# Block-sum copies moved from the Pool queue to the SP queue, and the last layer norm reordered around the final down-projection rows

A Trainium2 kernel in raw Bass, reviewed for correctness before it was run.

## The reference

~~~python
import math
import jax, jax.numpy as jnp
from jax import lax
import numpy as np
D_MODEL = 1024
BATCH = 1
SEQ = 512
DEPTH = 2
CONV_CH = D_MODEL // 2
CONV_WIDTH = 31
SGU_CH = D_MODEL // 2
SGU_GROUPS = 8
SGU_GROUP_CH = SGU_CH // SGU_GROUPS
SGU_CHUNK = 128
EVEN_IN = 2 * CONV_CH + 2 * SGU_CH
ATTN_GROUPS = ((128, 1), (512, 4), (2048, 16))
N_ATTN_GROUPS = len(ATTN_GROUPS)
HEADS_PER_GROUP = 8
HEAD_DIM = 128
ATTN_WIDTH = HEADS_PER_GROUP * HEAD_DIM
ODD_IN = N_ATTN_GROUPS * 3 * ATTN_WIDTH
ATTN_BLOCK = 128
ROT_DIM = HEAD_DIM // 4
ROPE_THETA = 500000.0
FFN_HIDDEN = ((-(-8 * D_MODEL // 3) + 255) // 256) * 256
N_EVEN = (DEPTH + 1) // 2
N_ODD = DEPTH // 2
DN_ALPHA = (2.0 * DEPTH) ** 0.25
DN_BETA = (8.0 * DEPTH) ** -0.25
LN_EPS = 1e-5
kernel_name = 'hybrid_conv_sgu_dilated_attn_deepnorm'
def layer_norm(x, g, b):
    xf = x.astype(jnp.float32)
    mu = jnp.mean(xf, axis=-1, keepdims=True)
    xc = xf - mu
    var = jnp.mean(xc * xc, axis=-1, keepdims=True)
    y = xc * lax.rsqrt(var + LN_EPS)
    return (y * g.astype(jnp.float32) + b.astype(jnp.float32)).astype(x.dtype)
def partial_rope(t, positions):
    half = ROT_DIM // 2
    inv_freq = ROPE_THETA ** (-jnp.arange(0, ROT_DIM, 2, dtype=jnp.float32) / ROT_DIM)
    ang = positions.astype(jnp.float32)[..., None] * inv_freq
    cos = jnp.cos(ang)[:, :, None, :]
    sin = jnp.sin(ang)[:, :, None, :]
    tf = t.astype(jnp.float32)
    r1, r2, rest = tf[..., :half], tf[..., half:ROT_DIM], tf[..., ROT_DIM:]
    out = jnp.concatenate([r1 * cos - r2 * sin, r2 * cos + r1 * sin, rest], axis=-1)
    return out.astype(t.dtype)
def dilated_window_attention(q, k, v, dilation, steps):
    B, S, H, Dh = q.shape
    Q = ATTN_BLOCK
    L = -(-S // dilation)
    L = -(-L // Q) * Q
    nb = L // Q
    S_pad = L * dilation
    pad = ((0, 0), (0, S_pad - S), (0, 0), (0, 0))
    def to_streams(t):
        t = jnp.pad(t, pad).reshape(B, L, dilation, H, Dh)
        return t.transpose(0, 2, 3, 1, 4).reshape(B, dilation, H, nb, Q, Dh)
    def with_prev(t):
        prev = jnp.pad(t, ((0, 0), (0, 0), (0, 0), (1, 0), (0, 0), (0, 0)))[:, :, :, :-1]
        return jnp.concatenate([prev, t], axis=4)
    qs = to_streams(q)
    kb = with_prev(to_streams(k))
    vb = with_prev(to_streams(v))
    s = jnp.einsum('brhnqd,brhnkd->brhnqk', qs, kb,
                   preferred_element_type=jnp.float32) * (Dh ** -0.5)
    qi = jnp.arange(Q)[:, None]
    kj = jnp.arange(2 * Q)[None, :]
    dist = Q + qi - kj
    band = (dist >= 0) & (dist <= steps)
    has_prev = (jnp.arange(nb)[:, None, None] > 0) | (kj[None] >= Q)
    valid = band[None] & has_prev
    s = jnp.where(valid, s, -jnp.inf)
    m = jnp.max(s, axis=-1, keepdims=True)
    p = jnp.exp(s - m)
    denom = jnp.sum(p, axis=-1, keepdims=True)
    o = jnp.einsum('brhnqk,brhnkd->brhnqd', p, vb.astype(jnp.float32)) / denom
    lse = (m + jnp.log(denom))[..., 0]
    o = o.reshape(B, dilation, H, L, Dh).transpose(0, 3, 1, 2, 4).reshape(B, S_pad, H, Dh)[:, :S]
    lse = lse.reshape(B, dilation, H, L).transpose(0, 3, 1, 2).reshape(B, S_pad, H)[:, :S]
    return o, lse
def conv_sgu_mixer(x, w_in, conv_w, conv_b, conv_ln_g, conv_ln_b,
                   sgu_ln_g, sgu_ln_b, w_spatial, b_spatial, w_out):
    B, S, _ = x.shape
    h = x @ w_in
    a_val = h[..., :CONV_CH]
    a_gate = h[..., CONV_CH:2 * CONV_CH]
    z = h[..., 2 * CONV_CH:]
    a = a_val * jax.nn.sigmoid(a_gate)
    a = lax.conv_general_dilated(a, conv_w[:, None, :].astype(a.dtype), window_strides=(1,),
                                 padding=[(CONV_WIDTH - 1, 0)],
                                 dimension_numbers=('NWC', 'WIO', 'NWC'),
                                 feature_group_count=CONV_CH) + conv_b
    a = jax.nn.silu(layer_norm(a, conv_ln_g, conv_ln_b))
    z = jax.nn.gelu(z, approximate=False)
    u, v = z[..., :SGU_CH], z[..., SGU_CH:]
    v = layer_norm(v, sgu_ln_g, sgu_ln_b).reshape(B, S // SGU_CHUNK, SGU_CHUNK, SGU_GROUPS, SGU_GROUP_CH)
    causal = jnp.tril(jnp.ones((SGU_CHUNK, SGU_CHUNK), dtype=w_spatial.dtype))
    sv = jnp.einsum('hts,bnshc->bnthc', w_spatial * causal, v) + b_spatial.T[None, None, :, :, None]
    g = u * sv.reshape(B, S, SGU_CH)
    return jnp.concatenate([a, g], axis=-1) @ w_out
def dilated_attention_mixer(x, positions, w_qkv, w_out):
    B, S, _ = x.shape
    qkv = (x @ w_qkv).reshape(B, S, N_ATTN_GROUPS, 3, HEADS_PER_GROUP, HEAD_DIM)
    outs, lses = [], []
    for gi, (window, dilation) in enumerate(ATTN_GROUPS):
        q = partial_rope(qkv[:, :, gi, 0], positions)
        k = partial_rope(qkv[:, :, gi, 1], positions)
        v = qkv[:, :, gi, 2]
        o, lse = dilated_window_attention(q, k, v, dilation, window // dilation)
        outs.append(o)
        lses.append(lse)
    wts = jax.nn.softmax(jnp.stack(lses, axis=0), axis=0)
    o = jnp.sum(wts[..., None] * jnp.stack(outs, axis=0), axis=0)
    return o.reshape(B, S, ATTN_WIDTH).astype(x.dtype) @ w_out
def swiglu(x, w_gate, w_up, w_down):
    return (jax.nn.silu(x @ w_gate) * (x @ w_up)) @ w_down
def setup_inputs(seed: int = 0) -> dict:
    key = jax.random.key(seed)
    ks = jax.random.split(key, 20)
    f32 = jnp.float32
    def nrm(k, shape, scale):
        return jax.random.normal(k, shape, f32) * scale
    x = jax.random.normal(ks[0], (BATCH, SEQ, D_MODEL), f32)
    positions = jnp.broadcast_to(jnp.arange(SEQ, dtype=jnp.int32), (BATCH, SEQ))
    ev_w_in = nrm(ks[1], (N_EVEN, D_MODEL, EVEN_IN), D_MODEL ** -0.5)
    ev_conv_w = nrm(ks[2], (N_EVEN, CONV_WIDTH, CONV_CH), CONV_WIDTH ** -0.5)
    ev_conv_b = nrm(ks[3], (N_EVEN, CONV_CH), 0.02)
    ev_conv_ln_g = 1.0 + nrm(ks[4], (N_EVEN, CONV_CH), 0.05)
    ev_conv_ln_b = nrm(ks[5], (N_EVEN, CONV_CH), 0.02)
    ev_sgu_ln_g = 1.0 + nrm(ks[6], (N_EVEN, SGU_CH), 0.05)
    ev_sgu_ln_b = nrm(ks[7], (N_EVEN, SGU_CH), 0.02)
    ev_w_spatial = nrm(ks[8], (N_EVEN, SGU_GROUPS, SGU_CHUNK, SGU_CHUNK), SGU_CHUNK ** -0.5)
    ev_b_spatial = 1.0 + nrm(ks[9], (N_EVEN, SGU_GROUPS, SGU_CHUNK), 0.1)
    ev_w_out = nrm(ks[10], (N_EVEN, CONV_CH + SGU_CH, D_MODEL), DN_BETA * (CONV_CH + SGU_CH) ** -0.5)
    od_w_qkv = nrm(ks[11], (N_ODD, D_MODEL, ODD_IN), D_MODEL ** -0.5)
    od_w_out = nrm(ks[12], (N_ODD, ATTN_WIDTH, D_MODEL), DN_BETA * ATTN_WIDTH ** -0.5)
    ffn_w_gate = nrm(ks[13], (DEPTH, D_MODEL, FFN_HIDDEN), D_MODEL ** -0.5)
    ffn_w_up = nrm(ks[14], (DEPTH, D_MODEL, FFN_HIDDEN), D_MODEL ** -0.5)
    ffn_w_down = nrm(ks[15], (DEPTH, FFN_HIDDEN, D_MODEL), DN_BETA * FFN_HIDDEN ** -0.5)
    ln_g = 1.0 + nrm(ks[16], (DEPTH, 2, D_MODEL), 0.05)
    ln_b = nrm(ks[17], (DEPTH, 2, D_MODEL), 0.02)
    return {'x': x, 'positions': positions,
            'ev_w_in': ev_w_in, 'ev_conv_w': ev_conv_w, 'ev_conv_b': ev_conv_b,
            'ev_conv_ln_g': ev_conv_ln_g, 'ev_conv_ln_b': ev_conv_ln_b,
            'ev_sgu_ln_g': ev_sgu_ln_g, 'ev_sgu_ln_b': ev_sgu_ln_b,
            'ev_w_spatial': ev_w_spatial, 'ev_b_spatial': ev_b_spatial, 'ev_w_out': ev_w_out,
            'od_w_qkv': od_w_qkv, 'od_w_out': od_w_out,
            'ffn_w_gate': ffn_w_gate, 'ffn_w_up': ffn_w_up, 'ffn_w_down': ffn_w_down,
            'ln_g': ln_g, 'ln_b': ln_b}
def reference(x, positions, ev_w_in, ev_conv_w, ev_conv_b, ev_conv_ln_g, ev_conv_ln_b,
              ev_sgu_ln_g, ev_sgu_ln_b, ev_w_spatial, ev_b_spatial, ev_w_out,
              od_w_qkv, od_w_out, ffn_w_gate, ffn_w_up, ffn_w_down, ln_g, ln_b):
    for layer in range(DEPTH):
        i = layer // 2
        if layer % 2 == 0:
            h = conv_sgu_mixer(x, ev_w_in[i], ev_conv_w[i], ev_conv_b[i], ev_conv_ln_g[i], ev_conv_ln_b[i],
                               ev_sgu_ln_g[i], ev_sgu_ln_b[i], ev_w_spatial[i], ev_b_spatial[i], ev_w_out[i])
        else:
            h = dilated_attention_mixer(x, positions, od_w_qkv[i], od_w_out[i])
        x = layer_norm(DN_ALPHA * x + h, ln_g[layer, 0], ln_b[layer, 0])
        x = layer_norm(DN_ALPHA * x + swiglu(x, ffn_w_gate[layer], ffn_w_up[layer], ffn_w_down[layer]),
                       ln_g[layer, 1], ln_b[layer, 1])
    return x
_drawn_inputs = setup_inputs
def setup_inputs(seed=0):
    import zlib
    import numpy as np
    out = dict(_drawn_inputs(seed))
    spreads = {}
    factors = {'ev_conv_b': 8.0,
     'ev_conv_ln_g': 6.241,
     'ev_conv_ln_b': 25.919,
     'ev_sgu_ln_g': 8.0,
     'ev_sgu_ln_b': 43.976,
     'ev_b_spatial': 3.469}
    for name, (base, spread) in spreads.items():
        noise = np.random.default_rng([zlib.crc32(name.encode()), seed]).standard_normal(out[name].shape)
        drawn = base * np.exp(spread * noise) if base else spread * noise
        out[name] = __import__('jax').numpy.asarray(drawn.astype(out[name].dtype))
    for name, factor in factors.items():
        out[name] = (out[name] * factor).astype(out[name].dtype)
    return out
~~~

## The kernel before

This version passed the check below.

Parts that the change does not touch are left out, as marked.

~~~python
from contextlib import ExitStack
import numpy as np
import concourse.bass as bass
from concourse import mybir
F32 = mybir.dt.float32
F32R = mybir.dt.float32r
I32 = mybir.dt.int32
ACT = mybir.ActivationFunctionType
ALU = mybir.AluOpType
AXX = mybir.AxisListType.X
P = 128
D_MODEL = 1024
SEQ = 512
TILES = SEQ // P
KD = D_MODEL // P
CONV_CH = D_MODEL // 2
CONV_WIDTH = 31
PAD = CONV_WIDTH - 1
CC = CONV_CH // P
SGU_GROUPS = 8
GROUP_CH = CONV_CH // SGU_GROUPS
HEADS = 8
DH = 128
ROT = DH // 4
ROPE_THETA = 500000.0
NG = 3
DIL = 4
FFN = 2816
KF = FFN // P
ALPHA = 4.0 ** 0.25
EPS = 1e-5
SCALE = float(DH) ** -0.5
MASKED = -3.0e38
SHIFT_TILES = TILES - 1
SCALED_PARTS = 5
SLAB = 1024
RING = 4
N_IN, N_OUT, N_UP, N_DOWN, N_ATT = 16, 8, 2 * KF, KF, 72
S_IN = 0
# ... lines 40 to 42 left out
S_ATT = S_DOWN0 + N_DOWN
# ... lines 44 to 46 left out
PAIRS = KF // 2
FRONT_ROWS = 2
SUM4_SLABS = (PAIRS + 1) // 2
S_REST = S_DOWN1 + 2 * PAIRS
S_SUM4 = S_REST + FRONT_ROWS
S_ROWS = S_SUM4 + SUM4_SLABS
N_SLABS = S_ROWS + PAIRS - FRONT_ROWS
OP_SLOTS = 4
QUAD = 4
TURNS = HEADS // QUAD
QK_SLABS = QUAD * NG * 2
V_SLABS = NG * 4
TURN_SLABS = QK_SLABS + V_SLABS
BLOCKS_A = 2 * TILES - 1
BLOCKS = BLOCKS_A + 2 * TILES
PLAIN_TILES = 2
UNITS = KF - PLAIN_TILES
HALF = SEQ // 2
WARM_PRODUCTS = 10
KH = KD // 2
HT_FIRST = 3
HT_RING = 9
C_FAR, C_NEAR, C_UT, C_FREQ, C_SIGN = 0, 256, 640, 768, 769
N_CONST = 770
CONST_ROOM = 816
MT = P // DIL
TWO_PI = 2.0 * np.pi
BIG = 2048.0
PI_A = (6.25, 17.0 / 512.0)
# ... lines 76 to 80 left out
ROUND_MAGIC = 1.5 * 2.0 ** 23
PI_SAFE = 3.1415925
def constant_table():
# ... lines 84 to 95 left out
    c[:, C_FREQ] = np.tile(freq, P // half)
    c[:, C_SIGN] = np.tile(np.concatenate([np.ones(half), -np.ones(half)]), P // ROT)
    return c
def trunk(nc, x, positions, ev_w_in, ev_conv_w, ev_conv_b, ev_conv_ln_g, ev_conv_ln_b, ev_sgu_ln_g,
# ... lines 100 to 102 left out
    with ctx:
        def sb(name, shape, dt=F32, scope=ctx):
            return scope.enter_context(nc.sbuf_tensor(name, shape, dt))
        def sem(name):
            return ctx.enter_context(nc.semaphore(name))
# ... lines 108 to 130 left out
        pq = ctx.enter_context(nc.psum_tensor("pq", [P, 8, 512], F32))
# ... lines 132 to 183 left out
        with ExitStack() as s:
# ... lines 185 to 204 left out
            t_rows = nc.dram_tensor("t_rows", (2 * PAIRS + SUM4_SLABS, P, SLAB), F32, kind="Internal").ap()
            v_rows = nc.dram_tensor("v_rows", (TURNS, SEQ, QUAD * DH), F32, kind="Internal").ap()
            far_rows = nc.dram_tensor("far_rows", (TURNS, SEQ * 2 * QUAD), F32, kind="Internal").ap()
            fac_rows = nc.dram_tensor("fac_rows", (TURNS, SEQ * QUAD), F32, kind="Internal").ap()
# ... lines 209 to 350 left out
        CONV_B, CONV_G, CONV_O, SGU_G, SGU_B = (CC * CONV_WIDTH + n * CC for n in range(5))
# ... lines 352 to 385 left out
        def qk_slab(s, c=0):
            h, g = divmod(s, NG)
            return S_ATT + h // QUAD * TURN_SLABS + 2 * (h % QUAD * NG + g) + c
        def v_slab(turn, k):
            return S_ATT + turn * TURN_SLABS + QK_SLABS + k
        def scored(s):
            h, g = divmod(s, NG)
            return (far_done, 2 * h + g) if g else (near_done, h + 1)
        def quarter_copied(head, q):
            if 0 < head < QUAD:
                return pt_act, 2 + 4 * (head - 1) + q + 1
            if q % 2:
                return pt_dve, 2 * max(0, head - QUAD + 1) + q // 2 + 1
            return pt_act, (0 if head == 0 else 14 + 2 * (head - QUAD)) + q // 2 + 1
        def turned_probs(head):
            return probs[(head - 5) // 2][:, :] if head in (5, 7) else probs_t[:, :]
        def head_rows(head):
            t_hi, t_lo = (ot_hi, ot_lo) if head < QUAD else (xt_hi, xt_lo)
            return t_hi[:, head % QUAD, :], t_lo[:, head % QUAD, :]
        def quarter(q):
            return q * 512, min(512, BLOCKS * P - q * 512)
        class Link:
            def __init__(self, eng, which):
                self.eng, self.sem, self.n = eng, which, 0
            def mark(self, ins):
                ins.then_inc(self.sem, 1)
                self.n = self.n + 1
                return self.n
            def wait(self, value=None):
                self.eng.wait_ge(self.sem, self.n if value is None else value)
        def row_blocks(slab):
            if S_SUM4 <= slab < S_ROWS:
                q = slab - S_SUM4
                return ht[:, 4 * q + 1:min(4 * q + 4, KF):2, 0:HALF]
            return pair_blocks(row_pair(slab))[:, 0:4:3, :]
        def slab_width(slab):
            return SLAB // 2 if slab == S_ROWS - 1 else SLAB
        def row_pair(slab):
            return slab - S_REST if slab < S_SUM4 else slab - S_ROWS + FRONT_ROWS
        def slab_view(slab):
            def chunks(w):
                return w.rearrange("(k p) n -> p k n", p=P)
            def cols(w, c):
                return chunks(w)[:, :, c * P:(c + 1) * P]
            def square(w, k, c0):
                return chunks(w)[:, k:k + 2, c0:c0 + 512]
# ... lines 432 to 440 left out
            if slab < S_UP0:
# ... lines 442 to 444 left out
                return rows(ev_w_out[0], s - 4)
            if S_ATT <= slab < S_OUT1:
                turn, n = divmod(slab - S_ATT, TURN_SLABS)
                if n < QK_SLABS:
                    return cols(od_w_qkv[0], (n // 2 % NG * 3 + n % 2) * HEADS + turn * QUAD + n // (2 * NG))
                g, a = divmod(n - QK_SLABS, 4)
                return square(od_w_qkv[0], 2 * a, (g * 3 + 2) * HEADS * DH + turn * QUAD * DH)
            if S_DOWN0 <= slab < S_ATT:
                return rows(ffn_w_down[0], slab - S_DOWN0)
            if S_OUT1 <= slab < S_UP1:
# ... lines 455 to 463 left out
        def _(sp):
            def load_view(slab, turns, view):
# ... lines 466 to 468 left out
                if behind_units:
                    layer, j = behind_units[0]
                    sp.wait_ge(d_lo_set if j % 2 else s4_set, layer * UNITS + UNITS - 1 + j // 2)
                elif slab >= RING:
                    sp.wait_ge(w_lo_ready, plain(slab - RING) + 1 + RING * turns)
                dst = w_stage[slot][:, 0:slab_width(slab)].rearrange("p (k n) -> p k n", k=view.shape[1])
                sp.dma_start(dst, view).then_inc(w_loaded[slot], 16)
            def load(slab):
                load_view(slab, 0, slab_view(slab))
            def load_ln(e, layer, which):
                if e:
                    sp.wait_ge(x_normed, 2 * SHIFT_TILES * e)
                    sp.wait_ge(x_normed_end, 2 * e)
                if e == 2:
                    sp.wait_ge(qk_set, HEADS * NG)
                for dst, src in ((norm_g, ln_g), (norm_b, ln_b)):
                    sp.dma_start(dst[:, :], src[layer, which:which + 1, :].partition_broadcast(P)
                                 ).then_inc(ln_loaded[e], 16)
            sp.dma_start(ident[:, :], ident_in).then_inc(ident_loaded, 16)
            for i in range(TILES):
                sp.dma_start(x_res[:, i, :], x[0, i * P:(i + 1) * P, :]).then_inc(x_loaded[i], 16)
                if i == 1:
                    load(0)
            for slab in range(1, RING):
                load(slab)
            sp.dma_start(par_rows[0:CONV_WIDTH, 0:CONV_CH], ev_conv_w[0]).then_inc(par_loaded, 16)
            for n, src in enumerate((ev_conv_b, ev_conv_ln_g, ev_conv_ln_b, ev_sgu_ln_g, ev_sgu_ln_b)):
                sp.dma_start(par_rows[4 * n:4 * n + 4, CONV_CH:CONV_CH + P],
                             src[0].rearrange("(c p) -> c p", p=P)).then_inc(par_loaded, 16)
            load(RING)
            sp.dma_start(wsp_raw[:, :, :], ev_w_spatial[0].rearrange("h t s -> t h s")).then_inc(wsp_loaded, 16)
            sp.dma_start(cst[:, 0:N_CONST], const_in).then_inc(cst_loaded, 16)
            load(RING + 1)
            for half in range(2):
                rows = ev_b_spatial[0].rearrange("(c two) t -> two c t", two=2)[half:half + 1]
                sp.dma_start(b_sp[half * GROUP_CH:(half + 1) * GROUP_CH, :, :], rows.broadcast_to([GROUP_CH, CC, P])
                             ).then_inc(sgu_loaded, 16)
            for slab in range(RING + 2, RING + 4):
# ... lines 507 to 510 left out
            def load_up(first, layer):
                gate_up = [w[layer].rearrange("(k p) (s n) -> p k s n", p=P, n=P) for w in (ffn_w_gate, ffn_w_up)]
                base = layer * UNITS
                for t in range(2):
                    for j in range(RING):
                        load_view(first + RING * t + j, 0, gate_up[j % 2][:, :, 2 * t + j // 2, :])
                with sp.Fori(2, N_UP // RING) as t:
                    for j in range(RING):
                        slot = (first + j) % RING
                        sp.wait_ge(d_lo_set if j % 2 else s4_set, base + 2 * t - 3 + j // 2)
                        sp.dma_start(w_stage[slot].rearrange("p (k n) -> p k n", n=P),
                                     gate_up[j % 2][:, :, 2 * t + j // 2, :]).then_inc(w_loaded[slot], 16)
            def load_down(first, layer, e, end):
                if layer:
                    sp.wait_ge(t_four, 16 * PAIRS)
                load(first)
                load(first + 1)
                load_ln(e, layer, 1)
                for slab in range(first + 2, end):
                    load(slab)
            load_up(S_UP0, 0)
            for q in range(TILES):
                sp.dma_start(pos_i[q * ROT:(q + 1) * ROT], positions[:, q * P:(q + 1) * P].partition_broadcast(ROT)
                             ).then_inc(rot_loaded, 16)
            load_down(S_DOWN0, 0, 1, S_ATT)
            for slab in range(S_ATT, S_OUT1):
                load(slab)
            load_ln(2, 1, 0)
            for slab in range(S_OUT1, S_UP1):
                load(slab)
            load_up(S_UP1, 1)
            load_down(S_DOWN1, 1, 3, N_SLABS)
            for i in range(SHIFT_TILES):
                sp.wait_ge(x_normed, 2 * (3 * SHIFT_TILES + i + 1))
                sp.dma_start(out[0, i * P:(i + 1) * P, :], x_res[:, i, :]).then_inc(out_stored, 16)
            for half in range(2):
                cols = slice(half * 512, (half + 1) * 512)
                sp.wait_ge(x_normed_end, 2 * 3 + half + 1)
                sp.dma_start(out[0, SHIFT_TILES * P:SEQ, cols], x_res[:, SHIFT_TILES, cols]).then_inc(out_stored, 16)
            sp.wait_ge(out_stored, 16 * (TILES + 1))
        @block.gpsimd
        def _(pool):
            pool.memset(ones[:, :], 1.0 / CONV_CH).then_inc(ones_set, 1)
# ... lines 554 to 559 left out
            def add_shift(e, i):
                for half in range(2):
                    pool.wait_ge(x_scaled, SCALED_PARTS * e + min(2 * i + half + 1, SCALED_PARTS))
                    xh = x_res[:, i, half * 512:(half + 1) * 512]
                    pool.tensor_tensor(xh, xh, norm_b[:, half * 512:(half + 1) * 512], ALU.add).then_inc(x_normed, 1)
# ... lines 565 to 600 left out
                    if w == CONV_WIDTH - 1:
                        pool.wait_ge(sum_begun, c + 1)
                        pool.wait_ge(tap_added, m + 1)
                        pool.tensor_tensor(acc[:, c, :], acc[:, c, :], tap_sum[:, c, :], ALU.add
                                           ).then_inc(chunk_summed, 1)
            norm(0, S_UP0)
            def feed_forward(down, e):
                with pool.Fori(0, N_DOWN // RING) as t:
                    for j in range(RING):
                        split_low(down + j, t)
                for slab in range(down + N_DOWN // RING * RING, down + N_DOWN):
                    split_low(slab)
                norm(e, down + N_DOWN)
            def block_sums(n):
                j, step = divmod(n, 4)
                left, right = slice(0, 512), slice(512, SLAB)
                def blocks(i):
                    upper, lower = (ffn_w_down[1][(2 * i + k) * P:(2 * i + k + 1) * P, :] for k in range(2))
                    return upper, lower, t_rows[2 * i], t_rows[2 * i + 1], t_rows[2 * PAIRS + i // 2][
                        :, (i % 2) * 512:(i % 2) * 512 + 512]
                if step % 2 == 0 and j < PAIRS:
                    upper, lower, both, own, four = blocks(j)
                    twice = both.rearrange("p (a n) -> p a n", a=2)
                    if step == 0:
                        pool.dma_start(own, upper).then_inc(t_copied, 16)
                        pool.dma_start(twice, lower[:, right].unsqueeze(1).broadcast_to([P, 2, 512])).then_inc(t_copied, 16)
                        pool.dma_start(four, lower[:, left]).then_inc(t_copied, 16)
                    else:
                        pool.wait_ge(t_copied, 48 * (j + 1))
                        pool.dma_start(twice, upper[:, right].unsqueeze(1).broadcast_to([P, 2, 512]), accum_op=ALU.add
                                       ).then_inc(t_two, 16)
                        pool.dma_start(own[:, right], upper[:, left], accum_op=ALU.add).then_inc(t_two, 16)
                if step % 2 and j:
                    upper, lower, both, own, four = blocks(j - 1)
                    if step == 1:
                        pool.wait_ge(t_two, 32 * j)
                        pool.dma_start(both[:, left], upper[:, left], accum_op=ALU.add).then_inc(t_three, 16)
                    else:
                        pool.wait_ge(t_three, 16 * j)
                        pool.dma_start(four, both[:, left], accum_op=ALU.add).then_inc(t_four, 16)
            feed_forward(S_DOWN0, 1)
            sums_begun = 0
            for slab in range(S_ATT + RING, S_UP1):
                split_low(slab)
                if (slab - S_ATT) % TURN_SLABS < QK_SLABS and sums_begun < 4 * PAIRS + 4:
                    block_sums(sums_begun)
                    sums_begun += 1
            norm(2, S_UP1)
            norm(3, N_SLABS)
        @block.tensor
        def _(pe):
            def slab_ready(slab, turns=0):
                pe.wait_ge(w_lo_ready, plain(slab) + 1 + RING * turns)
            def columns(slab, bank, tiles=(0, TILES)):
                hi, lo = (w[slab % RING][:, :].rearrange("p (k n) -> p k n", n=P) for w in (w_hi, w_lo))
                def at(a):
                    if S_ATT <= slab < S_OUT1 and tiles[1] - tiles[0] < TILES:
                        return by_stream(a)[:, :, tiles[0] * MT:tiles[1] * MT]
                    return a[:, tiles[0] * P:tiles[1] * P]
# ... lines 660 to 838 left out
            def down_by_blocks(down, done):
                def product(slab, side, t_hi, t_lo, part, tile, right, first=False, end=False, resumed=False):
                    cols = slice(part * HALF, (part + 1) * HALF)
                    for r in range(2):
# ... lines 843 to 845 left out
                for j in range(PAIRS):
                    both, own = down + 2 * j, down + 2 * j + 1
                    op, first, end = op_pair(j), j == 0, j == PAIRS - 1
                    def by_three(): return product(both, 0, *op, 2, 0, 1, first, end)
                    def by_two(): return product(both, 1, *op, 0, 0, 0, first, end)
                    def by_own(): return product(own, 0, *op, 3, 2, 0, first, end)
                    def by_own_two(): return product(own, 1, *op, 1, 2, 1, first, end)
                    slab_ready(both)
                    pe.wait_ge(op_lo_set, 2 * j + 1)
                    if not end:
# ... lines 856 to 863 left out
                        continue
                    slab_ready(own)
                    pe.wait_ge(op_lo_set, 2 * j + 2)
                    by_own()
                    by_three().then_inc(m_done, 1)
                    by_own_two().then_inc(m_done, 1)
                    by_two().then_inc(w_used, 2)
                def rows_ready(slab):
                    slab_ready(slab)
                    pe.wait_ge(op_lo_set, 2 * PAIRS + slab - S_REST + 1)
                def plain_rows(slab):
                    rows_ready(slab)
                    if slab == S_REST:
                        pe.wait_ge(corner_set, 1)
# ... lines 878 to 882 left out
                for slab in range(S_REST, S_SUM4):
                    plain_rows(slab)
                pe.wait_ge(corner_set, 4)
                for slab in range(S_SUM4, S_ROWS):
                    rows_ready(slab)
                    t_hi, t_lo = op_row(slab - S_REST)
                    if slab < S_ROWS - 1:
                        product(slab, 0, t_hi, t_lo, 0, 0, 0, resumed=True)
                        product(slab, 1, t_hi, t_lo, 1, 0, 0, resumed=True).then_inc(w_used, 1)
                        continue
                    for r in range(2):
                        last = tokens(slab, 0, 512, pq[:, 2 * r, :], t_hi, t_lo, r, False, True, True)
                        last.then_inc(w_used if r else acc_done, 1)
                for slab in range(S_ROWS, N_SLABS - 3):
                    plain_rows(slab)
                for slab in range(N_SLABS - 3, N_SLABS):
                    rows_ready(slab)
                for r in range(2):
                    for slab in range(N_SLABS - 3, N_SLABS):
                        t_hi, t_lo = op_row(slab - S_REST)
                        for side in range(2):
                            part = slice((1 - side) * HALF, (2 - side) * HALF)
                            last = tokens(slab, 512 * side, 512, pq[:, 2 * (2 + r) + side, :], t_hi[:, part], t_lo[:, part],
                                          r, False, slab == N_SLABS - 1, True)
                        if r:
                            last.then_inc(w_used, 1)
                    if r == 0:
                        last.then_inc(acc_done, 1)
            def feed_forward(layer, up, down, e):
                done, base = layer * KF, layer * UNITS
                lo_half, hi_half = slice(0, HALF), slice(HALF, SEQ)
                b11 = [t[:, 0:KH, lo_half] for t in (xt_hi, xt_lo)]
                b21 = [t[:, KH:KD, lo_half] for t in (xt_hi, xt_lo)]
                b22 = [t[:, KH:KD, hi_half] for t in (xt_hi, xt_lo)]
                t3 = [t[:, 0:KH, hi_half] for t in (xt_hi, xt_lo)]
# ... lines 918 to 1149 left out
        def _(act):
# ... lines 1151 to 1167 left out
            def norm(e, following, between=None):
# ... lines 1169 to 1179 left out
                def root(i):
                    act.wait_ge(ln_sq, e * TILES + i + 1)
                    act.activation(std[:, i:i + 1], sq_sum[:, i:i + 1], ACT.Sqrt, bias=eps[:, 0:1],
                                   scale=1.0 / D_MODEL).then_inc(ln_std, 1)
                def scale(i):
                    act.wait_ge(x_gained, e * TILES + i + 1)
                    act.wait_ge(ln_scale, e * SHIFT_TILES + i + 1)
                    if i < 2:
                        for half in range(2):
                            act.activation(x_res[:, i, half * 512:(half + 1) * 512], pq[:, 2 * i + half, :], ACT.Copy,
                                           scale=rstd[:, i:i + 1]).then_inc(x_scaled, 1)
                    else:
                        act.activation(halves(x_res[:, i, :]), tile_banks(i), ACT.Copy, scale=rstd[:, i:i + 1]
                                       ).then_inc(x_scaled, 1)
                def high(i):
                    if e < 3:
                        x_high(e + 1, i)
                def split(j):
                    if e < 3:
                        split_high(following + j)
                split(0)
                squares_of(0)
                root(0)
                if between:
                    between(0)
                scale(0)
                if between:
                    between(1)
                squares_of(1)
                root(1)
                if between:
                    between(2)
                if e == 3:
                    act.wait_ge(x_scaled, SCALED_PARTS * e + 2)
                    act.wait_ge(ln_loaded[e], 32)
                    act.activation(tile_banks(0), halves(norm_g[:, :]), ACT.Copy).then_inc(gain_copied, 1)
                scale(1)
                if between:
                    between(3)
                high(0)
                squares_of(2)
                high(1)
                root(2)
                split(1)
                scale(2)
                squares_of(3)
                root(3)
                split(2)
                split(3)
                high(2)
                high(3)
            act.wait_ge(ones_set, 2)
            act.activation(std[:, 0:1], eps[:, 0:1], ACT.Copy)
            x_high(0, 0)
# ... lines 1234 to 1239 left out
            def multiply_taps(slab):
                for n, c, w in conv_taps(slab):
# ... lines 1242 to 1249 left out
                    at = c * CONV_WIDTH + w
                    act.activation(product, a_pad[:, c, w:w + SEQ], ACT.Copy, scale=par[:, at:at + 1]
                                   ).then_inc(tap_product, 1)
            def split_and_taps(slab):
# ... lines 1254 to 1281 left out
            for i in range(TILES):
                act.activation(v_tok[:, i, :], v_tok[:, i, :], ACT.Identity, bias=shift[:, i:i + 1],
                               scale=rstd[:, i:i + 1]).then_inc(v_set, 1)
            for c in range(CC):
                act.wait_ge(w_used, S_IN + 12 + c + 1)
# ... lines 1287 to 1318 left out
            def feed_forward(layer, up, down, e):
                done, base = layer * KF, layer * UNITS
                slots = [(up + j) % RING for j in range(RING)]
                def high_x(n, dst, src, sign=1.0):
                    act.wait_ge(xsum_set, 4 * layer + n)
                    act.activation(dst, src, ACT.Copy, scale=sign).then_inc(xs_hi_set, 1)
                def plain_gate(j):
                    act.wait_ge(w_used, plain(up) + 2 * j + 1)
# ... lines 1327 to 1398 left out
                def high_row(slab):
                    split_high(slab)
                    m = slab - S_REST
                    if m < 2 * OP_SLOTS:
                        act.wait_ge(w_used, plain(down + 2 * (PAIRS - OP_SLOTS + m // 2) + 1) + 1)
                    else:
                        act.wait_ge(w_used, plain(slab - 2 * OP_SLOTS) + 1)
# ... lines 1406 to 1455 left out
                if layer:
# ... lines 1457 to 1461 left out
                    split_high(down + 3)
                    for j in range(2, PAIRS):
                        split_high(down + 2 * j)
                        split_high(down + 2 * j + 1)
                        high_sums(j)
                        high_own(j)
                    for slab in range(S_REST, S_SUM4):
                        high_row(slab)
                    for n, (dst, bank) in enumerate(((sums, 1), (gate, 5))):
                        act.wait_ge(m_done, n + 1)
                        for r in range(2):
                            last = act.activation(dst[:, r, :], pq[:, bank + 2 * r, :], ACT.Copy)
                        last.then_inc(m_kept_set, 1)
                    for slab in range(S_SUM4, S_ROWS + 4):
                        high_row(slab)
                    def between(n):
                        for slab in ((S_ROWS + 4,), (S_ROWS + 5,), (S_ROWS + 6,), (S_ROWS + 7, S_ROWS + 8))[n]:
                            high_row(slab)
                    norm(e, N_SLABS, between)
                    return
                high_ht(1)
                split_high(down + 1)
                split_high(down + 2)
                high_ht(2)
                unit_gate(last, last % 2)
                split_high(down + 3)
                for k in range(HT_FIRST, KF):
                    high_ht(k)
                    if RING <= k + 1 < KF:
                        split_high(down + k + 1)
                    if layer == 0 and k == 14:
                        rotary_tables()
                norm(e, down + N_DOWN)
            feed_forward(0, S_UP0, S_DOWN0, 1)
            def copy_qk(s):
# ... lines 1497 to 1500 left out
                for c in range(2):
                    src = ps[2 * (s % 2) + c][:, :]
                    dst = qk[:, s % 2, c, :]
                    if not g:
                        src = src.rearrange("p (r i m) -> p i r m", r=DIL, m=MT)
                        dst = dst.rearrange("p (i r m) -> p i r m", r=DIL, m=MT)
# ... lines 1507 to 1618 left out
        def _(dve):
            link = Link(dve, dve_link)
            def x_low(e, i):
                for half in range(2):
                    n = 2 * TILES * e + 2 * i + half + 1
                    dve.wait_ge(xt_hi_set, n)
                    dve.tensor_tensor(x_columns(e, xt_lo, half, i), x_turned(e, turn_bank(e, i, half)[:, :]),
                                      x_columns(e, xt_hi, half, i).bitcast(F32), ALU.subtract).then_inc(xt_set, 1)
            def norm_in(e, i):
                if e == 3 and i == 1:
                    dve.wait_ge(w_used, plain(S_ROWS))
                elif i < TILES - 1:
                    dve.wait_ge(acc_done, e * (TILES - 1) + i + (e < 3 or i == 0))
                else:
                    dve.wait_ge(w_used, plain((S_UP0, S_ATT, S_UP1, N_SLABS)[e]))
                banks = tile_banks(i)
                summed = halves(x_res[:, i, :]) if final_tile(e, i) else banks
# ... lines 1636 to 1659 left out
                dve.wait_ge(ln_std, e * TILES + i + 1)
                link.mark(dve.reciprocal(rstd[:, i:i + 1], std[:, i:i + 1]))
                link.wait()
                dve.wait_ge(x_gained, e * TILES + i + 1)
                for half in range(2):
                    cols = slice(half * 512, (half + 1) * 512)
                    dve.scalar_tensor_tensor(out=x_res[:, i, cols], in0=tile_banks(1 if e == 3 else i)[:, half, :], scalar=rstd[:, i:i + 1],
                                             in1=norm_b[:, cols], op0=ALU.mult, op1=ALU.add).then_inc(x_normed_end, 1)
            def norm(e, between=None):
                def low(i):
                    if e < 3:
                        x_low(e + 1, i)
                norm_in(e, 0)
                if between:
                    between(0)
                norm_gain(e, 0)
                norm_scale(e, 0)
                if between:
                    between(1)
                norm_in(e, 1)
                if between:
                    between(2)
                norm_gain(e, 1)
                norm_scale(e, 1)
                if between:
                    between(3)
                norm_in(e, 2)
                low(0)
                low(1)
                norm_gain(e, 2)
                norm_scale(e, 2)
                norm_in(e, 3)
                norm_gain(e, 3)
                norm_end(e, 3)
                low(2)
                low(3)
            for i in range(TILES):
                x_low(0, i)
            def gate_in(c):
                dve.wait_ge(sig_set, c + 1)
                dve.tensor_tensor(a_pad[:, c, PAD:PAD + SEQ], ps[2 * (c % 2)][:, :], sig[:, c % 2, :], ALU.mult
# ... lines 1701 to 1721 left out
            for half in range(2):
# ... lines 1723 to 1725 left out
                dve.tensor_tensor(wsp_t[:, 4 * half:4 * half + 4, :],
                                  ps[5 + half][:, :].rearrange("p (h n) -> p h n", n=P),
                                  cst[:, C_UT:C_UT + P].unsqueeze(1).broadcast_to([P, 4, P]), ALU.mult).then_inc(wsp_set, 1)
            dve.wait_ge(a_set, 1)
            dve.wait_ge(par_set, 1)
# ... lines 1731 to 1809 left out
            def rotary_angles(part):
                ang, k, r_lo = rot_tmp[:, 0, :], rot_tmp[:, 1, :], rot_tmp[:, 2, :]
                def turns_of(src, scale, phase):
                    link.mark(dve.tensor_scalar(k, src, scale, phase, ALU.mult, ALU.add))
                    link.wait()
# ... lines 1815 to 1839 left out
                elif part < 4:
# ... lines 1841 to 1847 left out
                    link.wait()
                    dve.tensor_scalar(r, r, -PI_SAFE, None, ALU.max).then_inc(angles_set, 1)
                else:
                    dve.wait_ge(tables_set, 2)
                    link.mark(dve.tensor_scalar(sin_t[:, :], sin_t[:, :], cst[0:ROT, C_SIGN:C_SIGN + 1], None, ALU.mult))
                    link.wait()
            def feed_forward(layer, up, e):
# ... lines 1855 to 1957 left out
                def sums_of(j):
# ... lines 1959 to 1967 left out
                    dve.wait_ge(h_sum_set, 2 * j + 1)
                    dve.tensor_tensor(room[:, 2, :], room[:, 1, :], blocks[:, 1, :], ALU.add).then_inc(h_sum_set, 1)
                def fourth_sum(j):
                    blocks, room = pair_blocks(j), pair_sums(j)
                    dve.wait_ge(h_sum_set, 2 * j + 2)
                    dve.tensor_tensor(blocks[:, 0, :], blocks[:, 3, :], room[:, 2, :], ALU.subtract).then_inc(h_four_set, 1)
                def low_sums(j):
                    hi, lo = (t[:, 0:3 * HALF].rearrange("p (b n) -> p b n", n=HALF) for t in op_pair(j))
# ... lines 1976 to 1981 left out
                def low_row(slab):
# ... lines 1983 to 1986 left out
                    if slab < S_SUM4 or slab >= S_ROWS:
                        dve.wait_ge(h_four_set, row_pair(slab) + 1)
                    dve.wait_ge(op_hi_set, 2 * PAIRS + m + 1)
                    dve.tensor_tensor(lo, src, hi.bitcast(F32), ALU.subtract).then_inc(op_lo_set, 1)
                def corners(n):
# ... lines 1992 to 2001 left out
                    for r in range(2):
# ... lines 2003 to 2006 left out
                        elif n == 1:
                            last = dve.scalar_tensor_tensor(out=c12, in0=both, scalar=-1.0, in1=c12, op0=ALU.mult,
                                                            op1=ALU.subtract)
                        elif n == 2:
                            last = dve.tensor_tensor(c21, c21, both, ALU.add)
                        else:
                            last = dve.scalar_tensor_tensor(out=c22, in0=c21, scalar=-1.0, in1=gate[:, r, :], op0=ALU.mult,
                                                            op1=ALU.subtract)
                    last.then_inc(corner_set, 1)
                def down_by_blocks():
# ... lines 2017 to 2026 left out
                    sums_of(2)
                    for j in range(2, PAIRS):
                        low_slab(S_DOWN1 + 2 * j)
                        fourth_sum(j)
                        if j < PAIRS - 1:
                            sums_of(j + 1)
                        low_slab(S_DOWN1 + 2 * j + 1)
                        low_sums(j)
                        low_own(j)
                    for slab in range(S_REST, S_SUM4):
                        low_row(slab)
                    for n in range(4):
                        corners(n)
                    for slab in range(S_SUM4, S_ROWS + 3):
                        low_row(slab)
                    def between(n):
                        for slab in ((S_ROWS + 3,), (S_ROWS + 4,), (S_ROWS + 5,), range(S_ROWS + 6, N_SLABS))[n]:
                            low_row(slab)
                    dve.wait_ge(corner_set, 4)
                    norm(3, between)
                def unit_step(u, par, static=None):
                    sum4(u + 1, 1 - par)
                    low_d(u, par)
                    low_s12(u + 1)
                    corner_11(u + 1, 1 - par)
                    corner_22(u, par)
                    more = static is None or static < UNITS - 2
                    if more:
                        low_a1(u + 2, par)
                    low_s3(u + 1)
                    if more:
                        sum31(u + 2, par, None if static is None else static + 2)
# ... lines 2059 to 2066 left out
                    corner_12(u, par)
                    if layer and not more:
                        low_d(u + 1, 1 - par, static + 1)
                        corner_22(u + 1, 1 - par)
                        low_own(0)
                    elif not more:
                        corner_22(u + 1, 1 - par)
                    unit_hidden(u, par)
# ... lines 2075 to 2246 left out
_INS = ["x", "positions", "ev_w_in", "ev_conv_w", "ev_conv_b", "ev_conv_ln_g", "ev_conv_ln_b", "ev_sgu_ln_g",
        "ev_sgu_ln_b", "ev_w_spatial", "ev_b_spatial", "ev_w_out", "od_w_qkv", "od_w_out", "ffn_w_gate",
        "ffn_w_up", "ffn_w_down", "ln_g", "ln_b"]
def kernel(**inputs):
# ... lines 2251 to 2255 left out
    for name, value in given:
        a = np.ascontiguousarray(value)
        arrays[f"in_{name}_dram"] = a
        args.append(nc.dram_tensor(f"in_{name}_dram", a.shape, mybir.dt.from_np(a.dtype), kind="ExternalInput").ap())
    args.append(nc.dram_tensor("out_0_dram", (1, SEQ, D_MODEL), F32, kind="ExternalOutput").ap())
# ... lines 2261 to 2264 left out
~~~

## The change

The plain DRAM-to-DRAM copies that seed the block sums of the second down projection move from the GpSimd queue to SP. GpSimd keeps only the accumulating DMAs, re-spaced over the four steps of each pair. In the last layer norm, ScalarE and VectorE now split the remaining rows right after the statistics of tiles 0 and 1, before the gain and scale work, so that TensorE receives its last slabs earlier. TensorE also waits for each of the last three slabs just before its first use instead of for all three at once.

~~~diff
--- before.py
+++ after.py
@@ -412,8 +412,12 @@
                 self.n = self.n + 1
                 return self.n
             def wait(self, value=None):
                 self.eng.wait_ge(self.sem, self.n if value is None else value)
+        def block_rows(j):
+            upper, lower = (ffn_w_down[1][(2 * j + n) * P:(2 * j + n + 1) * P, :] for n in range(2))
+            return upper, lower, t_rows[2 * j], t_rows[2 * j + 1], t_rows[2 * PAIRS + j // 2][
+                :, (j % 2) * 512:(j % 2) * 512 + 512]
         def row_blocks(slab):
             if S_SUM4 <= slab < S_ROWS:
                 q = slab - S_SUM4
                 return ht[:, 4 * q + 1:min(4 * q + 4, KF):2, 0:HALF]
@@ -532,10 +536,21 @@
             for q in range(TILES):
                 sp.dma_start(pos_i[q * ROT:(q + 1) * ROT], positions[:, q * P:(q + 1) * P].partition_broadcast(ROT)
                              ).then_inc(rot_loaded, 16)
             load_down(S_DOWN0, 0, 1, S_ATT)
+            def copy_blocks(j):
+                upper, lower, both, own, four = block_rows(j)
+                sp.dma_start(own, upper).then_inc(t_copied, 16)
+                sp.dma_start(both.rearrange("p (a n) -> p a n", a=2),
+                             lower[:, 512:SLAB].unsqueeze(1).broadcast_to([P, 2, 512])).then_inc(t_copied, 16)
+                sp.dma_start(four, lower[:, 0:512]).then_inc(t_copied, 16)
+            sums_begun = 0
             for slab in range(S_ATT, S_OUT1):
                 load(slab)
+                if slab >= S_ATT + RING and (slab - S_ATT) % TURN_SLABS < QK_SLABS:
+                    if sums_begun % 4 == 2:
+                        copy_blocks(sums_begun // 4)
+                    sums_begun += 1
             load_ln(2, 1, 0)
             for slab in range(S_OUT1, S_UP1):
                 load(slab)
             load_up(S_UP1, 1)
@@ -612,33 +627,24 @@
                     split_low(slab)
                 norm(e, down + N_DOWN)
             def block_sums(n):
                 j, step = divmod(n, 4)
+                upper, _, both, own, _ = block_rows(min(j, PAIRS - 1))
+                earlier_upper, _, earlier, _, four = block_rows(max(j - 1, 0))
                 left, right = slice(0, 512), slice(512, SLAB)
-                def blocks(i):
-                    upper, lower = (ffn_w_down[1][(2 * i + k) * P:(2 * i + k + 1) * P, :] for k in range(2))
-                    return upper, lower, t_rows[2 * i], t_rows[2 * i + 1], t_rows[2 * PAIRS + i // 2][
-                        :, (i % 2) * 512:(i % 2) * 512 + 512]
-                if step % 2 == 0 and j < PAIRS:
-                    upper, lower, both, own, four = blocks(j)
-                    twice = both.rearrange("p (a n) -> p a n", a=2)
-                    if step == 0:
-                        pool.dma_start(own, upper).then_inc(t_copied, 16)
-                        pool.dma_start(twice, lower[:, right].unsqueeze(1).broadcast_to([P, 2, 512])).then_inc(t_copied, 16)
-                        pool.dma_start(four, lower[:, left]).then_inc(t_copied, 16)
-                    else:
-                        pool.wait_ge(t_copied, 48 * (j + 1))
-                        pool.dma_start(twice, upper[:, right].unsqueeze(1).broadcast_to([P, 2, 512]), accum_op=ALU.add
-                                       ).then_inc(t_two, 16)
-                        pool.dma_start(own[:, right], upper[:, left], accum_op=ALU.add).then_inc(t_two, 16)
-                if step % 2 and j:
-                    upper, lower, both, own, four = blocks(j - 1)
-                    if step == 1:
-                        pool.wait_ge(t_two, 32 * j)
-                        pool.dma_start(both[:, left], upper[:, left], accum_op=ALU.add).then_inc(t_three, 16)
-                    else:
-                        pool.wait_ge(t_three, 16 * j)
-                        pool.dma_start(four, both[:, left], accum_op=ALU.add).then_inc(t_four, 16)
+                if step == 0 and j:
+                    pool.wait_ge(t_two, 32 * j)
+                    pool.dma_start(earlier[:, left], earlier_upper[:, left], accum_op=ALU.add).then_inc(t_three, 16)
+                elif step == 1 and j < PAIRS:
+                    pool.wait_ge(t_copied, 48 * (j + 1))
+                    pool.dma_start(both.rearrange("p (a n) -> p a n", a=2),
+                                   upper[:, right].unsqueeze(1).broadcast_to([P, 2, 512]), accum_op=ALU.add
+                                   ).then_inc(t_two, 16)
+                elif step == 2 and j < PAIRS:
+                    pool.dma_start(own[:, right], upper[:, left], accum_op=ALU.add).then_inc(t_two, 16)
+                elif step == 3 and j:
+                    pool.wait_ge(t_three, 16 * j)
+                    pool.dma_start(four, earlier[:, left], accum_op=ALU.add).then_inc(t_four, 16)
             feed_forward(S_DOWN0, 1)
             sums_begun = 0
             for slab in range(S_ATT + RING, S_UP1):
                 split_low(slab)
@@ -894,12 +900,12 @@
                         last = tokens(slab, 0, 512, pq[:, 2 * r, :], t_hi, t_lo, r, False, True, True)
                         last.then_inc(w_used if r else acc_done, 1)
                 for slab in range(S_ROWS, N_SLABS - 3):
                     plain_rows(slab)
-                for slab in range(N_SLABS - 3, N_SLABS):
-                    rows_ready(slab)
                 for r in range(2):
                     for slab in range(N_SLABS - 3, N_SLABS):
+                        if r == 0:
+                            rows_ready(slab)
                         t_hi, t_lo = op_row(slab - S_REST)
                         for side in range(2):
                             part = slice((1 - side) * HALF, (2 - side) * HALF)
                             last = tokens(slab, 512 * side, 512, pq[:, 2 * (2 + r) + side, :], t_hi[:, part], t_lo[:, part],
@@ -1201,22 +1207,20 @@
                 squares_of(0)
                 root(0)
                 if between:
                     between(0)
-                scale(0)
-                if between:
-                    between(1)
+                else:
+                    scale(0)
                 squares_of(1)
                 root(1)
                 if between:
-                    between(2)
+                    between(1)
+                    scale(0)
                 if e == 3:
                     act.wait_ge(x_scaled, SCALED_PARTS * e + 2)
                     act.wait_ge(ln_loaded[e], 32)
                     act.activation(tile_banks(0), halves(norm_g[:, :]), ACT.Copy).then_inc(gain_copied, 1)
                 scale(1)
-                if between:
-                    between(3)
                 high(0)
                 squares_of(2)
                 high(1)
                 root(2)
@@ -1474,9 +1478,9 @@
                         last.then_inc(m_kept_set, 1)
                     for slab in range(S_SUM4, S_ROWS + 4):
                         high_row(slab)
                     def between(n):
-                        for slab in ((S_ROWS + 4,), (S_ROWS + 5,), (S_ROWS + 6,), (S_ROWS + 7, S_ROWS + 8))[n]:
+                        for slab in ((S_ROWS + 4, S_ROWS + 5), range(S_ROWS + 6, N_SLABS))[n]:
                             high_row(slab)
                     norm(e, N_SLABS, between)
                     return
                 high_ht(1)
@@ -1671,19 +1675,16 @@
                         x_low(e + 1, i)
                 norm_in(e, 0)
                 if between:
                     between(0)
+                    norm_in(e, 1)
+                    between(1)
                 norm_gain(e, 0)
                 norm_scale(e, 0)
-                if between:
-                    between(1)
-                norm_in(e, 1)
-                if between:
-                    between(2)
+                if not between:
+                    norm_in(e, 1)
                 norm_gain(e, 1)
                 norm_scale(e, 1)
-                if between:
-                    between(3)
                 norm_in(e, 2)
                 low(0)
                 low(1)
                 norm_gain(e, 2)
@@ -2039,9 +2040,9 @@
                         corners(n)
                     for slab in range(S_SUM4, S_ROWS + 3):
                         low_row(slab)
                     def between(n):
-                        for slab in ((S_ROWS + 3,), (S_ROWS + 4,), (S_ROWS + 5,), range(S_ROWS + 6, N_SLABS))[n]:
+                        for slab in ((S_ROWS + 3, S_ROWS + 4), range(S_ROWS + 5, N_SLABS))[n]:
                             low_row(slab)
                     dve.wait_ge(corner_set, 4)
                     norm(3, between)
                 def unit_step(u, par, static=None):
~~~

## The check

The check is the build for the chip, then a run in the instruction-level simulator with its race detector on. The run must end, and the outputs must be finite and agree with the reference within bounds. The ways it can end:

A. it passes
B. a data race: two accesses to the same memory (SBUF, PSUM or DRAM) that nothing orders, a PSUM bank conflict among them
C. a semaphore race: a wait that different increments can meet, or an increment or clear that is not ordered with a wait and can change what the wait sees
D. deadlock or hang: instructions wait on each other for ever, whether the build finds the cycle, the simulator stops, or the run times out
E. NaN or inf turns up in an output or on the way
F. wrong values: finite, but they differ from the reference by more than the check allows
G. a read of memory that was never written or still holds another tile's data, or an access out of bounds
H. the build refuses the kernel: no space, an operand or instruction that the hardware rules do not allow, or a check of the builder such as low-precision accumulation
I. the chip stops the program with an error

## The review, before the run

Constants: `KF` = 22, `PAIRS` = 11, `S_ATT` = 90, `S_OUT1` = 162, `S_UP1` = 170, `S_REST` = 236, `S_SUM4` = 238, `S_ROWS` = 244, `N_SLABS` = 253.

**Copy counts.** On SP the qualifying offsets from `S_ATT` are 4..23 and 36..59, which is 44 visits. `sums_begun % 4 == 2` therefore fires for j = 0..10, giving 33 DMAs and a final `t_copied` of 528 = 48·11. Pool counts the same offsets and adds 72..75, so `block_sums` runs n = 0..47. At j = 11 only the third sum (n = 44, `t_two` 352) and the fourth sum (n = 47, `t_three` 176) remain. `t_four` ends at 176, which is what `load_down` waits for.

**One semaphore for several copies.** The Trainium skill, "DMA: Bandwidth & Descriptors", warns that two DMAs in flight on one semaphore can meet a wait early. This is the main suspicion, since SP could run ahead of Pool.
- Pool waits `t_copied >= 48 * (j + 1)` at n = 4j+1 and only then runs `split_low` for the slab of n = 4j+2.
- SP issues `copy_blocks(j + 1)` after `load` of the slab of n = 4j+6. That load waits on `w_lo_ready` for the slab four earlier, which is the slab of n = 4j+2.
- Across the jump from offset 23 to 36 the margin only grows: n = 22 is offset 38 and waits for offset 34.

So pair j+1 is issued only after pair j's wait has been met.

**Deadlock in the opposite direction.** Pool at offset 5 waits for copy 0. SP issues copy 0 after loading offset 6, which needs only offset 2 split. In general SP needs a slab three before the one Pool has just split, so there is no cycle.

**DRAM hazards.**
- `twice` and `own` accumulate after all three copies have landed.
- The third sum waits for both `t_two` increments of its pair, and the fourth waits for `t_three`.
- Later increments of `t_two` and `t_three` are issued after the matching wait.
- `earlier` and `four` come from `block_rows(max(j - 1, 0))`, the right pair.
- Accumulation stays on GpSimd, where the skill requires it. The SP copies are F32 to F32 with a repeated source, which is allowed.

**Row order in the last norm.** ScalarE splits up to 247 before the norm, then 248–249, then 250–252. VectorE splits up to 246, then 247–248, then 249–252. Every slab is covered once and in order.
- `low_row(248)` needs `high_row(248)`, which follows `squares_of(0)` and `root(0)`. These need `norm_in(3, 0)`, which VectorE has already run.
- `high_row(248)` and `high_row(249)` need low rows 244–245 and TensorE through 245. All of that is available.
- `norm_in(3, 1)` needs TensorE through 243, and `squares_of(1)` follows it.
- `high_row(251)` and `high_row(252)` need low rows 247–248 for the loads, and TensorE through 247–248 for the ring. VectorE has issued those low rows.
- VectorE then finishes 249–252 before its gains. ScalarE reaches `scale(0)` after 252.

The chain is acyclic provided `root(0)` does not wait for `norm_gain(0)`. The increment of `ln_sq` is in an omitted part. The squares are taken on ScalarE before the gain, and `sq_sum` has one column per tile, so ScalarE itself should raise it. This is the place of least trust: if VectorE's gain step raised it, the two engines would wait on each other.

**PSUM.** Tiles 0 and 1 use banks 0–3, and the last TensorE products use banks 4–7. `scale(0)` on banks 0–1 may overlap `norm_gain(1)` on 2–3; these are different banks. The gain copy into `tile_banks(0)` still waits `x_scaled` 17, which the two `scale(0)` instructions just before it supply.

**Small columns.** `root(1)` now comes ahead of the reciprocal of tile 0, and `std[:, i:i+1]` and `rstd[:, i:i+1]` are disjoint columns.

**TensorE tail.** `rows_ready` runs under `r == 0` before each slab's first use. The r = 1 pass follows all three waits. `acc_done` and `w_used` counts are unchanged.

**Other norms.** Without `between`, both engines keep the old order. The arithmetic and its operands do not change anywhere.

Chances: A 90%, B 2%, C 2%, D 3%, E 0.5%, F 1%, G 0.5%, H 0.7%, I 0.3%.

Forecast: A

## The result

The version passed the check. It also gave the right result on a Trainium2 chip.

## Which parts matter

Each of these was run through the same check:

- the change without its part at lines 536 to 640 (from `for slab in range(S_ATT, S_OUT1):`) of the kernel before: passed the check
- the change without its part at lines 898 to 1207 (from `for slab in range(N_SLABS - 3, N_SLABS):`) of the kernel before: deadlocked ("DeadlockException: Deadlock detected! / simulate(): machine quiescent with 11 timeline(s) still parked — deadlock: /   core 0 I-1017: parked on SemWait { wait: SyncWait { sync_type: semaphore, id: 162, ant_name: Some("x_scaled"), wait_mode: sem_ge_imm, wait_value: Some(16), wait_reg: None }, receive_overhead_ns: 35 }")

## Why

**Row order in the last norm.** This is the part the runs show to be tight. On VectorE, `norm(3, between)` now runs `norm_in(e, 0)`, `between(0)` (low rows 247–248), `norm_in(e, 1)`, `between(1)` (low rows 249–252), and only then `norm_gain(e, 0)` and `norm_scale(e, 0)`. ScalarE must therefore produce the high parts of all rows up to 252 before it waits for anything from the gain steps. It does: `between(0)` splits 248–249, `between(1)` splits 250–252, and `scale(0)` follows directly.

The second left-out run decides what that order is worth. It takes back the TensorE edit and the first ScalarE edit. For e = 3 ScalarE then runs `between(0)`, `scale(0)`, `between(1)`, with the new `between(1)` and a second `scale(0)` still further on. The cycle reads as follows.
- ScalarE stands at `scale(0)`, which waits `x_gained` at 3·4 + 0 + 1 = 13 and `ln_scale` at 3·3 + 0 + 1 = 10. Its `high_row(250)` comes later in its code.
- VectorE stands in `between(1)` at `low_row(250)`, which waits `w_hi_ready`, raised in `high_row(250)`. Its `norm_gain(e, 0)` and `norm_scale(e, 0)` come later in its code.
- Each engine therefore waits for something that stands behind the other's wait.

The tool names `x_scaled` at 16. That is 5·3 + 1, the wait of Pool's `add_shift` for tile 0, first half, in the last norm. Pool is a victim: `scale(0)` never gave that increment. The lines that raise `x_gained` and `ln_scale` are left out, so their setters are inferred from the names and from the deadlock.

The same run also restored the three `rows_ready` waits ahead of both r passes. By the printed waits these are harmless: `norm_in(3, 0)` needs `acc_done` 10, `norm_in(3, 1)` needs `plain(S_ROWS)`, and rows 248–249 are consumed before TensorE reaches those waits. That edit alone was not run.

**Start of the chain.** `root(0)` waits `ln_sq` before ScalarE reaches `between(1)`. If that increment came from VectorE's gain step, the full version would also lock. It passed, so it does not.

**Copies moved to SP.** All pairs share `t_copied`. Pool waits `48 * (j + 1)` at n = 4j+1, before `split_low` of the slab of n = 4j+2. SP issues pair j+1 at n = 4j+6, after a `load` that waits for that very split (for j = 4, across the jump from offset 23 to 36, for a later one). No increment of pair j+1 can help meet pair j's wait. With `% 4 == 1` the load would need only the split of n = 4j+1, which precedes Pool's wait, so a semaphore race would open (not run). Issuing pair j four or more visits later, at n = 4j+6 or after, would make SP wait for a split behind Pool's own wait, a deadlock (not run).

The run without this part passed. The norm edits thus do not need the move, and that run says nothing about the move's margin.

**Accumulating DMAs.** The third sum waits `t_two` at 32 per pair, the fourth waits `t_three` at 16 per pair, and `load_down` waits `t_four` at 176 before reading the rows.

**Not settled.** No timing is shown, so it is open whether either move is faster.

## On a chip

The chip run gave the right result, but one run does not cover every order in which DMA completions can arrive. The Trainium skill's page "DMA: Bandwidth & Descriptors" says that increments of two in-flight DMAs on one semaphore can meet a wait early. Here that is excluded by the code, through the `w_lo_ready` wait in SP's `load` and the position of Pool's `t_copied` wait, rather than by timing.

## The review in hindsight

The forecast was right. The deciding step for the norm was the row-by-row trace, above all "VectorE then finishes 249–252 before its gains. ScalarE reaches `scale(0)` after 252." The second left-out run confirms that this order carries the design: with `scale(0)` ahead of rows 250–252 on ScalarE, the check deadlocks.

The deciding step for the copies was the count that pair j+1 is issued only after `w_lo_ready` for the slab of n = 4j+2, which Pool splits after its wait. It settled the shared semaphore with numbers. The separate count that copy 0 follows the load of offset 6, which needs only the split of offset 2, settled the opposite deadlock.

One weakness is emphasis. The review gave least trust to `root(0)` and who raises `ln_sq`. The place the runs show to be fragile is further on, the position of `scale(0)` relative to `between(1)`. The review stated that position as a fact and did not say that VectorE's new order depends on it.

## What to carry to other kernels

When work between two engines is moved ahead of a step on one engine, write both engines' orders side by side and check that the other engine produces that work before it waits for the moved step. Here half of such a paired reorder deadlocked, and the waiter in the message was a third engine downstream. When DMAs that share a completion semaphore move to another queue, find the wait that keeps the next group from being issued before the previous group's wait is met, and count it with slab numbers.
